# A change to a kernel

A Trainium2 kernel in raw Bass. Each change is traced through the code before it is run; then its result is given, and at the end why.

## The inputs

From the reference program:

~~~python
D_MODEL = 1024
BATCH = 1
SEQ = 256
DEPTH = 1
DEC_BATCH = 1
DEC_SEQ = 512
PAST_LEN = 128
GRID_W = 64
NA_WIDTH = D_MODEL // 2
NA_HEAD_DIM = 64
NA_HEADS = NA_WIDTH // NA_HEAD_DIM
NA_KH = 8
NA_KW = 16
NA_QB = 16
NA_KB = 32
RWKV_WIDTH = D_MODEL - NA_WIDTH
RWKV_HEAD_DIM = 64
RWKV_HEADS = RWKV_WIDTH // RWKV_HEAD_DIM
DECAY_LORA = 64
ICLR_LORA = 64
GATE_LORA = 128
RWKV_SPLITS = (RWKV_WIDTH, RWKV_WIDTH, RWKV_WIDTH, DECAY_LORA, DECAY_LORA, ICLR_LORA, ICLR_LORA, GATE_LORA)
RWKV_IN = sum(RWKV_SPLITS)
IN_WIDTH = 3 * NA_WIDTH + RWKV_IN
N_GROUPS = 4
EXPERTS_PER_GROUP = 8
N_EXPERTS = N_GROUPS * EXPERTS_PER_GROUP
EXPERT_HIDDEN = 512
TOP_K_IN_GROUP = 2
MOE_BLOCK = 256
NORM_EPS = 1e-6
LNX_EPS = 64e-5
MASK_VALUE = -1e30
kernel_name = 'hybrid_na_rwkv7_hmoe_encoder'
~~~

The reference program's inputs, by name, type and shape:

~~~text
x_prompt: float32 [1, 256, 1024]
x_sample: float32 [1, 512, 1024]
c_prompt: float32 [1, 1024]
c_sample: float32 [1, 1024]
ada_w: float32 [1, 1024, 6144]
ada_b: float32 [1, 6144]
norm1_g: float32 [1, 1024]
norm2_g: float32 [1, 1024]
w_in: float32 [1, 1024, 3456]
na_rpb: float32 [1, 8, 15, 31]
rwkv_mu: float32 [1, 2, 1920]
rwkv_w0: float32 [1, 2, 512]
rwkv_w2: float32 [1, 2, 64, 512]
rwkv_a0: float32 [1, 2, 512]
rwkv_a2: float32 [1, 2, 64, 512]
rwkv_g2: float32 [1, 128, 512]
rwkv_kk: float32 [1, 512]
rwkv_ka: float32 [1, 512]
rwkv_rk: float32 [1, 8, 64]
rwkv_lnx_g: float32 [1, 512]
rwkv_lnx_b: float32 [1, 512]
w_out: float32 [1, 1024, 1024]
router_g_w: float32 [1, 1024, 4]
router_g_b: float32 [1, 4]
router_e_w: float32 [1, 1024, 32]
router_e_b: float32 [1, 32]
exp_w1: float32 [1, 32, 1024, 512]
exp_w3: float32 [1, 32, 1024, 512]
exp_w2: float32 [1, 32, 512, 1024]
final_g: float32 [1024]
~~~

## The kernel

This version passes the check below. Parts that the changes do not touch are left out, as marked.

~~~python
from contextlib import ExitStack
import numpy as np
import concourse.bass as bass
import concourse.mybir as mybir
f32 = mybir.dt.float32
f16 = mybir.dt.float16
i32 = mybir.dt.int32
u32 = mybir.dt.uint32
ALU = mybir.AluOpType
ACT = mybir.ActivationFunctionType
AX = mybir.AxisListType.X
P = 128
D = 1024
KD = D // P
# ... lines 15 to 17 left out
TOK = NT * P
W = 512
HD = 64
NH = W // HD
NPAIR = NH // 2
GW = 64
QB, KB = 16, 32
# ... lines 25 to 31 left out
MAX_OVER = 2 * TOK // BLK
# ... lines 33 to 41 left out
        self.eng, self.sem, self.n = eng, sem, 0
# ... lines 43 to 48 left out
    def link(self, ins):
        self.wait(self.done(ins))
def constants():
# ... lines 52 to 58 left out
    seen = [np.concatenate([j < t, j <= t], 1), np.concatenate([j >= t, j > t], 1)]
# ... lines 60 to 66 left out
    before = np.zeros((P, P), np.float32)
# ... lines 68 to 72 left out
    mask = np.zeros((3, P, KB), np.float32)
    for kind, n in enumerate((0, 1, 3)):
        cols = n * QB + qc
        start = np.clip(n * QB - QB // 2, 0, GW - KB)
        win = np.clip(cols - 8, 0, GW - 16)
        kc = start + np.arange(KB)
# ... lines 79 to 90 left out
def band(n):
    return min(max(n * QB - QB // 2, 0), GW - KB)
def build(nc, A, O, upto=7):
    ctx = ExitStack()
    with ctx:
        sems = {}
        def sem(name):
            if name not in sems:
                sems[name] = nc.alloc_semaphore(name=name)
            return sems[name]
        def dram(name, shape, dt=f32):
            return nc.dram_tensor(name, shape, dt, kind="Internal").ap()
        ARENA = 53200
        arena = ctx.enter_context(nc.sbuf_tensor("arena", [P, ARENA], f32))
        top = [0]
        def take(n):
            at = top[0]
            top[0] += n
            assert top[0] <= ARENA, top[0]
            return arena[:, at:at + n]
        bank = [ctx.enter_context(nc.psum_tensor(f"bank{i}", [P, 512], f32))[:, :] for i in range(8)]
        v_dram = dram("v_scratch", [TOK, W])
        dir_dram = dram("direction_scratch", [2, 3, NT, P, W])
        h2_dram = dram("h2_scratch", [TOK, D])
# ... lines 115 to 117 left out
        ident = take(P)
        eps = take(2)
        modp = take(6 * D)
        catT = take(KD * TOK).rearrange("p (c t) -> p c t", c=KD)
        hT = catT
        base5 = top[0]
        ident16 = take(P // 2).bitcast(f16)
        kk_row, ka_row, rk_row, lg_row, lb_row = (take(W) for _ in range(5))
# ... lines 126 to 129 left out
        base4 = top[0]
        qT = take(NPAIR * TOK).rearrange("p (c t) -> p c t", c=NPAIR)
        kT = take(NPAIR * TOK).rearrange("p (c t) -> p c t", c=NPAIR)
        base3 = top[0]
        top[0] = base3
        adaw = [take(KD * 512).rearrange("p (k n) -> p k n", k=KD) for _ in range(2)]
        NWIN = 3
        winb = [take(KD * P).rearrange("p (k n) -> p k n", k=KD) for _ in range(NWIN)]
        lz = take(3 * TOK).rearrange("p (c t) -> p c t", c=3)
# ... lines 139 to 143 left out
        at_rkv = top[0]
        top[0] = base5 + P // 2 + 5 * W
        xb = [take(D) for _ in range(2)]
        hb = [take(D) for _ in range(2)]
# ... lines 148 to 150 left out
        adab = [take(512) for _ in range(2)]
        zs = [take(TOK) for _ in range(2)]
        top[0] = at_rkv
        x_tile = [A["x_sample"][0, t * P:(t + 1) * P, :] for t in range(NT_S)] + \
                 [A["x_prompt"][0, t * P:(t + 1) * P, :] for t in range(NT_P)]
        ada_v = A["ada_w"][0].rearrange("(k p) n -> p k n", p=P)
        win_v = A["w_in"][0].rearrange("(k p) n -> p k n", p=P)
# ... lines 158 to 164 left out
        def sp_phase1(sp):
            small = [(ident, A["c_ident"]), (eps, A["c_eps"]), (ident16, A["c_ident16"]),
                     (kk_row, A["rwkv_kk"][0].partition_broadcast(P)), (ka_row, A["rwkv_ka"][0].partition_broadcast(P)),
                     (rk_row, A["rwkv_rk"][0].partition_broadcast(P)), (lg_row, A["rwkv_lnx_g"][0].partition_broadcast(P)),
                     (lb_row, A["rwkv_lnx_b"][0].partition_broadcast(P)),
                     (n1_row, A["norm1_g"][0].partition_broadcast(P)), (sel, A["c_sel"]), (mu[:, :, 0:2], A["mu"]),
                     (cT, A["c_cols"])]
            sp.dma_start(small[-1][0], small[-1][1]).then_inc(sem("consts_in"), 16)
            def wide(i):
# ... lines 174 to 177 left out
                if kind == "ada":
                    sp.dma_start(adaw[i % 2], ada_v[:, :, c * 512:(c + 1) * 512]).then_inc(s, 16)
                    sp.dma_start(adab[i % 2][0:1, :], A["ada_b"][0:1, c * 512:(c + 1) * 512]).then_inc(s, 16)
# ... lines 181 to 212 left out
        def act_phase1(act):
# ... lines 214 to 222 left out
            def rms(t):
# ... lines 224 to 227 left out
                own.done(nc.scalar.activation(stat[:, t, 1:2], stat[:, t, 0:1], ACT.Sqrt, bias=eps[:, 0:1]))
# ... lines 229 to 235 left out
            for i, (kind, c, _) in enumerate(order):
                b0, b1 = bank[4 + i % 2], bank[6 + i % 2]
                act.wait_ge(sem("proj_mm"), i + 1)
                if kind in "qk":
                    dst = qT if kind == "q" else kT
                    s = float(HD) ** -0.5 if kind == "q" else 1.0
                    for lo, hi, src in ((0, T_S, b0), (T_S, TOK, b1[:, 0:T_P])):
# ... lines 243 to 247 left out
                else:
# ... lines 249 to 254 left out
                    nc.scalar.mul(dst[:, T_S:TOK], b1[:, 0:T_P], mu[:, c, 2:3]).then_inc(sem("proj_act"), 1)
# ... lines 256 to 280 left out
        def dve_phase1(dve):
            own = Own(dve, sem("dve_own"))
            dve.wait_ge(sem("consts_in"), 16 * 12)
            own.link(nc.vector.tensor_tensor(mu[:, :, 2], mu[:, :, 0], mu[:, :, 1], ALU.add))
            nc.vector.tensor_scalar(mu[:, :, 2], mu[:, :, 2], -1.0, 1.0, ALU.mult, ALU.add).then_inc(sem("mu_ready"), 1)
            n = 0
            for m in range(2):
                for g in range(2):
                    for hf in range(2):
# ... lines 290 to 293 left out
                        else:
                            ins = nc.vector.scalar_tensor_tensor(dst, bank[n % 2], 1.0, n1_row[:, hf * 512:(hf + 1) * 512],
                                                                 ALU.add, ALU.mult)
# ... lines 297 to 302 left out
            for t in range(NT):
# ... lines 304 to 310 left out
                nc.vector.tensor_tensor(hb[t % 2], hb[t % 2], rows[:, group(t), 0, :], ALU.add).then_inc(sem("h_ready"), 1)
# ... lines 312 to 314 left out
            for i, (kind, c, _) in enumerate(order):
# ... lines 316 to 322 left out
                own.done(nc.vector.scalar_tensor_tensor(dst[:, 1:T_S], b0[:, 0:T_S - 1], mu[:, c, 0:1], dst[:, 1:T_S], ALU.mult, ALU.add))
                k = own.done(nc.vector.scalar_tensor_tensor(dst[:, T_S + 1:TOK], b1[:, 0:T_P - 1], mu[:, c, 0:1], dst[:, T_S + 1:TOK], ALU.mult, ALU.add))
                own.wait(k)
                nc.vector.scalar_tensor_tensor(dst[:, 0:T_S - 1], b0[:, 1:T_S], mu[:, c, 1:2], dst[:, 0:T_S - 1], ALU.mult, ALU.add).then_inc(sem("z_ready"), 1)
                nc.vector.scalar_tensor_tensor(dst[:, T_S:TOK - 1], b1[:, 1:T_P], mu[:, c, 1:2], dst[:, T_S:TOK - 1], ALU.mult, ALU.add).then_inc(sem("z_ready"), 1)
                if c < ZLORA and i >= 4:
                    dve_z_evac(dve, i - 1)
        def pe_phase1(pe):
# ... lines 331 to 347 left out
                for g in range(2):
                    for hf in range(2):
                        if n >= 2:
                            pe.wait_ge(sem("row_ready"), n - 1)
                        c = m * 2 + hf
                        nc.tensor.matmul(bank[n % 2], sel[:, g, :], modp[:, c * 512:(c + 1) * 512], start=True, stop=True).then_inc(sem("row_mm"), 1)
                        n += 1
            for t in range(NT):
                pe.wait_ge(sem("h_ready"), t + 1)
                for hf in range(2):
                    if t:
                        pe.wait_ge(sem("hT_act" if hf == 0 else "hT_dve"), t)
                    for k in range(4):
                        ins = nc.tensor.transpose(bank[2 + hf][:, k * P:(k + 1) * P], hb[t % 2][:, (hf * 4 + k) * P:(hf * 4 + k + 1) * P], ident)
                    ins.then_inc(sem("hT_mm"), 1)
            pe.wait_ge(sem("hT_act"), NT)
            pe.wait_ge(sem("hT_dve"), NT)
            def z_transposes(i):
                pe.wait_ge(sem("z_ready"), 2 * i + 2)
                if i >= 5:
                    pe.wait_ge(sem("z_act"), i - 4)
                    pe.wait_ge(sem("z_dve"), i - 4)
                for t in range(NT):
                    dst = bank[i % 2][:, t * P:(t + 1) * P] if t < NT_S else bank[2 + i % 2][:, (t - NT_S) * P:(t - NT_S + 1) * P]
                    ins = nc.tensor.transpose(dst, zs[i % 2][:, t * P:(t + 1) * P], ident)
                ins.then_inc(sem("z_tr"), 1)
            for i, (kind, c, _) in enumerate(order):
                pe.wait_ge(sem(f"win_in{i % NWIN}"), 16 * (i // NWIN + 1))
                if i >= 2:
                    pe.wait_ge(sem("proj_act"), 2 * (i - 1))
                    if order[i - 2][0] == "z":
                        pe.wait_ge(sem("z_ready"), 2 * (i - 1))
                for k in range(KD):
                    nc.tensor.matmul(bank[4 + i % 2], winb[i % NWIN][:, k, :], hT[:, k, 0:T_S], start=(k == 0), stop=(k == KD - 1))
                    ins = nc.tensor.matmul(bank[6 + i % 2][:, 0:T_P], winb[i % NWIN][:, k, :], hT[:, k, T_S:TOK], start=(k == 0), stop=(k == KD - 1))
                ins.then_inc(sem("proj_mm"), 1)
                if 4 <= i <= 15:
                    z_transposes(i - 1)
                if i >= TMOD:
                    if i == TMOD:
                        pe.wait_ge(sem("z_act"), 12)
                        pe.wait_ge(sem("z_dve"), 12)
                    mod(i - TMOD + 4, i - TMOD + 4)
            pe.wait_ge(sem("wide_in0"), 32 * (NCHUNK // 2 + 1))
            pe.wait_ge(sem("mod_ready"), NCHUNK)
            pe.wait_ge(sem("z_act"), 12)
            pe.wait_ge(sem("z_dve"), 12)
            for t in range(NT):
                if t >= 2:
                    pe.wait_ge(sem("v_ready"), t - 1)
                for k in range(KD):
                    ins = nc.tensor.matmul(bank[2 + t % 2], hT[:, k, t * P:(t + 1) * P], adaw[0][:, k, :], start=(k == 0), stop=(k == KD - 1))
                ins.then_inc(sem("v_mm"), 1)
        GR = [T_S // GW, T_P // GW]
        TOFF = [0, T_S]
        top[0] = base3
        w_lora = take(5 * W).rearrange("p (j c) -> p j c", j=5)
        lrow = take(4 * W).rearrange("p (j c) -> p j c", j=4)
        nrm = take(NT * NH)
        bias = take(3 * NH * 8 * KB).rearrange("p (k h c) -> p k h c", k=3, h=NH)
        window = take(3 * KB).rearrange("p (k c) -> p k c", k=3)
        at_lz = base3 + 2 * KD * 512 + NWIN * KD * P
        assert top[0] <= at_lz
        top[0] = at_lz + 3 * TOK
        sq2 = take(W)
        bon = take(W)
        at_band = top[0]
        sg = catT.rearrange("p c t -> p (c t)").rearrange("p (b d q c) -> p b d q c", b=2, d=2, q=3)
        top[0] = at_band
        vb = [take(W) for _ in range(2)]
        top[0] = base3
        vb += [take(W) for _ in range(NQB * 3 - 3)]
        assert top[0] <= base3 + 9 * W
        top[0] = at_lz + 3 * TOK
        vb.append(take(W))
        def band_load(sp, g, n):
            for m in range(GR[g]):
                r0 = TOFF[g] + m * GW + band(n)
                s = m // 4 if g == 0 else 2
                sp.dma_start(vband(n, s)[32 * (m % 4):32 * (m % 4) + 32, :], v_dram[r0:r0 + KB, :]).then_inc(sem(f"band_in{g}{n}"), 16)
# ... lines 428 to 441 stand in the diff
            band_load(sp, 0, 0)
            for t in range(NT):
                sp.wait_ge(sem("key_ready"), t + 1)
                sp.dma_start(dir_dram[:, :, t].rearrange("d q p c -> p (d q) c"), sg[:, t % 2].rearrange("p d q c -> p (d q) c")).then_inc(sem(f"sig_out{t % 2}"), 16)
            sp.wait_ge(sem("sig_out0"), 16 * NT // 2)
# ... lines 447 to 453 stand in the diff
                pool.wait_ge(sem("kk_raw"), t + 1)
                if t:
                    pool.wait_ge(sem("kk_sum"), t)
                nc.gpsimd.tensor_tensor(sq2, kkn[:, t, :], kkn[:, t, :], ALU.mult).then_inc(sem("kk_sq"), 1)
                if t:
                    bonus_terms(pool, own, t - 1)
            bonus_terms(pool, own, NT - 1)
        def bonus_terms(pool, own, t):
            pool.wait_ge(sem("key_ready"), t + 1)
            if t:
                pool.wait_ge(sem("bonus_read"), t)
            nc.gpsimd.tensor_tensor(bon, sg[:, t % 2, 0, 2, :], sg[:, t % 2, 1, 2, :], ALU.add).then_inc(sem("keys_added"), 1)
            pool.wait_ge(sem("keys_added"), t + 1)
            own.link(nc.gpsimd.tensor_tensor(bon, bon, rkv[:, 0, t, :], ALU.mult))
            nc.gpsimd.tensor_tensor(bon, bon, rk_row, ALU.mult).then_inc(sem("bonus_ready"), 1)
        def act_phase2(act):
            nc.scalar.activation(lz[:, 0, :], lz[:, 0, :], ACT.Tanh).then_inc(sem("lz_act"), 1)
            nc.scalar.activation(lz[:, 2, :], lz[:, 2, :], ACT.Sigmoid).then_inc(sem("lz_act"), 1)
            for t in range(NT):
                act.wait_ge(sem("pre_ready"), 4 * t + 4)
                nc.scalar.activation(sg[:, t % 2, :, 0:2, :], sg[:, t % 2, :, 0:2, :], ACT.Sigmoid).then_inc(sem("sig_ready"), 1)
                act.wait_ge(sem("lora_mm"), 5 * t + 5)
                nc.scalar.copy(gate[:, t, :], bank[4]).then_inc(sem("gate_ready"), 1)
            act.wait_ge(sem("kk_sum"), NT)
# ... lines 478 to 483 stand in the diff
                    if t:
                        if j < 4:
                            pe.wait_ge(sem("pre_ready"), 4 * (t - 1) + j + 1)
                        else:
                            pe.wait_ge(sem("gate_ready"), t)
                    c = 2 if j == 4 else j % 2
                    nc.tensor.matmul(bank[j], lz[:, c, t * P:(t + 1) * P], w_lora[:, j, :], start=True, stop=True).then_inc(sem("lora_mm"), 1)
        def dve_phase2(dve):
            own = Own(dve, sem("dve_own2"))
            dve.wait_ge(sem("lora_in"), 16 * 9)
            def key_sum(t):
                dve.wait_ge(sem("kk_sq"), t + 1)
                nc.vector.reduce_sum(nrm[:, t * NH:(t + 1) * NH], sq2.rearrange("p (h c) -> p h c", h=NH), AX).then_inc(sem("kk_sum"), 1)
            def before_sigmoid(t):
                if t >= 2:
                    dve.wait_ge(sem(f"sig_out{t % 2}"), 16 * (t // 2))
                    dve.wait_ge(sem("keys_added"), t - 1)
                for j in range(4):
                    dve.wait_ge(sem("lora_mm"), 5 * t + j + 1)
                    nc.vector.tensor_tensor(sg[:, t % 2, j // 2, j % 2, :], bank[j], lrow[:, j, :], ALU.add).then_inc(sem("pre_ready"), 1)
            def bonus_sum(t):
                dve.wait_ge(sem("bonus_ready"), t + 1)
                nc.vector.reduce_sum(bonus[:, t, :], bon.rearrange("p (h c) -> p h c", h=NH), AX).then_inc(sem("bonus_read"), 1)
            before_sigmoid(0)
            for t in range(NT):
                if t == 0:
                    before_sigmoid(1)
                key_sum(t)
                dve.wait_ge(sem("sig_ready"), t + 1)
                keys = [sg[:, t % 2, d, 2, :] for d in range(2)]
                for d in range(2):
                    own.done(nc.vector.scalar_tensor_tensor(keys[d], sg[:, t % 2, d, 1, :], -1.0, ka_row, ALU.add, ALU.mult))
                own.wait(own.n - 1)
                own.done(nc.vector.scalar_tensor_tensor(keys[0], keys[0], 1.0, rkv[:, 1, t, :], ALU.add, ALU.mult))
                own.wait(own.n)
                nc.vector.scalar_tensor_tensor(keys[1], keys[1], 1.0, rkv[:, 1, t, :], ALU.add, ALU.mult).then_inc(sem("key_ready"), 1)
                if 1 <= t < NT - 1:
                    before_sigmoid(t + 1)
                if t:
                    bonus_sum(t - 1)
            bonus_sum(NT - 1)
            dve.wait_ge(sem("kk_root"), 1)
            own.link(nc.vector.tensor_scalar(nrm, nrm, 1e-12, None, ALU.max))
            own.link(nc.vector.reciprocal(nrm, nrm))
            for t in range(NT):
                k3 = kkn[:, t, :].rearrange("p (h c) -> p h c", h=NH)
                s3 = nrm[:, t * NH:(t + 1) * NH].unsqueeze(2).to_broadcast([P, NH, HD])
                nc.vector.tensor_tensor(k3, k3, s3, ALU.mult)
            dve.wait_ge(sem("bias_in"), 16 * 4)
            mask_bias(0)
        def mask_bias(k):
# ... lines 535 to 545 stand in the diff
        def sp_phase3(sp):
            for g in range(2):
                for n in range(NQB):
                    if (g, n) != (0, 0):
                        band_load(sp, g, n)
        def pool_phase3(pool):
# ... lines 552 to 575 stand in the diff
                                   bank[5 + (j // 2) % 2][:, 0:GR[g] * QB].rearrange("p (r c) -> p r c", c=QB)).then_inc(sem("o_ready"), 1)
        def dve_phase3(dve):
            own = Own(dve, sem("dve_own3"))
            def inverse(i):
                nq = GR[items[i][0]] * QB
                dve.wait_ge(sem("p_exp"), i + 1)
                nc.vector.reciprocal(pinv[0:nq, i:i + 1], psum_row[0:nq, i:i + 1]).then_inc(sem("p_inv"), 1)
# ... lines 583 to 599 stand in the diff
                    hp = slice(64 * (h % 2), 64 * (h % 2) + 64)
                    if i >= 3:
# ... lines 602 to 619 stand in the diff
                    pe.wait_ge(sem("pT_ready"), j + 1)
                    if h == 0 and (g, n) != (0, 0):
                        pe.wait_ge(sem(f"band_in{g}{n}"), 16 * GR[g])
                    if j >= 4 and h % 2 == 0:
                        pe.wait_ge(sem("o_ready"), j // 2 - 1)
                    for s in range(2 - g):
                        ins = nc.tensor.matmul(bank[5 + (j // 2) % 2][hp, 0:nq], vband(n, 2 if g else s)[:, h * HD:(h + 1) * HD],
                                               pT[j % 2][:, s * P:s * P + nq], start=(s == 0), stop=(s == 1 - g))
                    ins.then_inc(sem("o_mm"), 1)
        top[0] = base4
        tri = take(2 * P).rearrange("p (d c) -> p d c", d=2)
        midc = take(4).rearrange("p (d c) -> p d c", d=2)
        seen = take(2 * 512).rearrange("p (d c) -> p d c", d=2)
        pairm = take(P)
        sgw = [take(3 * W).rearrange("p (q c) -> p q c", q=3) for _ in range(2)]
        cin, cinv = take(W), take(W)
        tok_ar = take(2 * W).rearrange("p (q c) -> p q c", q=2)
        tok_bk = [take(2 * W).rearrange("p (q c) -> p q c", q=2) for _ in range(2)]
        bkT = take(2 * W).rearrange("p (q j c) -> p q j c", q=2, j=NPAIR)
        arT = take(2 * W).rearrange("p (q j c) -> p q j c", q=2, j=NPAIR)
        ar4 = take(NPAIR * 512).rearrange("p (j c) -> p j c", j=NPAIR)
        Lb = take(NH * 3 * P).rearrange("p (h r c) -> p h r c", h=NH, r=3)
        Lk = take(NPAIR * 512).rearrange("p (j c) -> p j c", j=NPAIR)
        inv = take(NH * 192).bitcast(f16).rearrange("p (h c) -> p h c", h=NH)
        cme = take(8).rearrange("p (j m) -> p j m", m=2)
        cend = take(W).rearrange("p (j c) -> p j c", j=NPAIR)
        state = [take(W) for _ in range(2)]
        stp = [take(W).rearrange("p (j c) -> p j c", j=NPAIR) for _ in range(2)]
        rhs, u0, res = kk_row, ka_row, rk_row
        u1 = res
        rhs16, res16 = take(W // 2).bitcast(f16), take(W // 2).bitcast(f16)
        yacc = catT[:, 4:8, :].rearrange("p c t -> p (c t)").rearrange("p (t c) -> p t c", t=NT)
        IA, IR, IB, IK = range(4)
        steps = [(d, t) for i in range(NT_S) for d, t in ((0, i), (1, NT_S - 1 - i))] + \
                [(d, t) for i in range(NT_P) for d, t in ((0, NT_S + i), (1, NT - 1 - i))]
        fresh = (0, 1, 2 * NT_S, 2 * NT_S + 1)
        def tok(n, q):
            return tok_ar[:, q, :] if q in (IA, IR) else tok_bk[n % 2][:, q - IB, :]
        def hcol(h):
            return slice(h * HD, (h + 1) * HD)
        def lcol(h, r, d):
            at = (h % 2) * 256 + (r ^ d) * P
            return slice(at, at + P)
        ACT_HEADS, DVE_HEADS = (0, 2, 3, 5, 7), (1, 4, 6)
        def wait_level(eng, n, l, h):
            name, heads = ("inv_act", ACT_HEADS) if h in ACT_HEADS else ("inv_dve", DVE_HEADS)
            eng.wait_ge(sem(name), (LEVELS * n + l) * len(heads) + heads.index(h) + 1)
        def levels_out(eng, n):
            wait_level(eng, n, LEVELS - 1, ACT_HEADS[-1])
            wait_level(eng, n, LEVELS - 1, DVE_HEADS[-1])
        STEPS = len(steps)
        def sp_phase4(sp):
            for dst, src in ((tri, A["c_tri"]), (midc, A["c_mid"]), (seen, A["c_seen"]), (pairm, A["c_pair"])):
                sp.dma_start(dst, src).then_inc(sem("consts4_in"), 16)
            for n, (d, t) in enumerate(steps):
                if n >= 2:
                    sp.wait_ge(sem("mid_mm"), n - 1)
                    sp.wait_ge(sem("atok_ready"), n - 1)
                    sp.wait_ge(sem("ktok_ready"), n - 1)
                sp.dma_start(sgw[n % 2], dir_dram[d, :, t].rearrange("q p c -> p q c")).then_inc(sem(f"sig_in{n % 2}"), 16)
            sp.wait_ge(sem("y_ready"), STEPS)
            for dst, src in ((sel5, A["c_sel"]), (n2_row, A["norm2_g"][0].partition_broadcast(P))):
                sp.dma_start(dst, src).then_inc(sem("sel5_in"), 16)
            sp.dma_start(wout, A["w_out"][0].rearrange("(k p) n -> p k n", p=P)).then_inc(sem("wout_in"), 16)
            sp.wait_ge(sem("wout_in"), 16)
        def pool_phase4(pool):
            own = Own(pool, sem("pool_own4"))
            nc.gpsimd.memset(ar4, 0.0).then_inc(sem("zero4"), 1)
            nc.gpsimd.memset(yacc, 0.0).then_inc(sem("zero4"), 1)
            pool.wait_ge(sem("consts4_in"), 64)
            def rows(n):
                t = steps[n][1]
                pool.wait_ge(sem(f"sig_in{n % 2}"), 16 * (n // 2 + 1))
                if n >= 2:
                    pool.wait_ge(sem("st_mm"), n - 1)
                last = own.done(nc.gpsimd.tensor_tensor(tok(n, IB), kkn[:, t, :], sgw[n % 2][:, 1, :], ALU.mult))
                if n:
                    pool.wait_ge(sem("tr_mm"), 4 * n)
                pool.wait_ge(sem("exps"), 3 * n + 2)
                own.wait(last)
# ... lines 700 to 702 left out
            def together(n, q):
                for hh in range(2):
                    hp = slice(64 * hh, 64 * hh + 64)
# ... lines 706 to 735 left out
        def tiles_of(g):
            return slice(0, NT_S) if g == 0 else slice(NT_S, NT)
# ... lines 738 to 747 left out
        def scale_shift(eng, own, g):
# ... lines 749 to 752 left out
            own.link(eng.tensor_tensor(yacc[:, ts], yacc[:, ts], lb_row.unsqueeze(1).to_broadcast([P, nt, W]), ALU.add))
            own.link(eng.tensor_tensor(yacc[:, ts], yacc[:, ts], rkv[:, 2, ts], ALU.add))
            eng.tensor_tensor(gate[:, ts], gate[:, ts], yacc[:, ts], ALU.mult).then_inc(sem("rec_tok"), 1)
        def act_phase4(act):
# ... lines 757 to 759 left out
            def decays(n, part):
                if part == 0:
# ... lines 762 to 765 left out
                    nc.scalar.activation(cinv, bank[1], ACT.Exp, scale=DECAY).then_inc(sem("exps"), 1)
                elif part == 1:
                    nc.scalar.activation(cin, bank[1], ACT.Exp, scale=-DECAY).then_inc(sem("exps"), 1)
                elif part == 2:
                    act.wait_ge(sem("cex_ready"), n + 1)
                    nc.scalar.activation(sgw[n % 2][:, 0, :], sgw[n % 2][:, 0, :], ACT.Exp, scale=-DECAY).then_inc(sem("exps"), 1)
                elif part == 3:
                    act.wait_ge(sem("mid_mm"), n + 1)
                    nc.scalar.activation(cme, bank[3][:, 0:8].rearrange("p (j m) -> p j m", m=2), ACT.Exp, scale=-DECAY).then_inc(sem("cme_ready"), 1)
            for part in range(4):
                decays(0, part)
            for n, (d, t) in enumerate(steps):
# ... lines 778 to 792 left out
                for l in range(LEVELS):
# ... lines 794 to 805 left out
                    if n == N0 + 3 and l == 4:
                        act.wait_ge(sem("y_var"), NT_S)
                        nc.scalar.activation(nrm_of(0), nrm_of(0), ACT.Sqrt, scale=1.0 / HD, bias=eps[:, 1:2]).then_inc(sem("y_root"), 1)
            u0_out(STEPS - 1)
            n = 0
            for m, to, which in MODS[:3]:
                for g in range(2):
                    for hf in range(2):
# ... lines 814 to 816 left out
                        if n == 8:
                            act.wait_ge(sem("y_var"), NT_S + 1)
                            nc.scalar.activation(nrm_of(1), nrm_of(1), ACT.Sqrt, scale=1.0 / HD, bias=eps[:, 1:2]).then_inc(sem("y_root"), 1)
                        act.wait_ge(sem("row5_mm"), n + 1)
                        cols = slice(hf * 512, hf * 512 + 512)
                        nc.scalar.activation(to[:, g, cols] if which is None else to[:, g, which, cols], bank[6 + n % 2], ACT.Copy,
                                             bias=1.0 if which == 1 else 0.0).then_inc(sem("row5_ready"), 1)
# ... lines 824 to 828 left out
        def dve_phase4(dve):
# ... lines 830 to 836 left out
            def residual16(n):
                own.wait(own.n)
                dve.wait_ge(sem("nu_mm"), n + 1)
                nc.vector.scalar_tensor_tensor(res16, bank[0], U_SCALE, res, ALU.mult, ALU.add).then_inc(sem("res16_ready"), 1)
            def solution(n):
                dve.wait_ge(sem("du_mm"), n + 1)
                nc.vector.scalar_tensor_tensor(u1, bank[1], 1.0 / U_SCALE, u0, ALU.mult, ALU.add).then_inc(sem("u1_ready"), 1)
            def advance(n):
                d, t = steps[n]
                dve.wait_ge(sem("st_mm"), n + 1)
                own.link(nc.vector.tensor_tensor(state[d], bank[3], stp[n % 2].rearrange("p j c -> p (j c)"), ALU.add))
# ... lines 848 to 851 left out
                nc.vector.tensor_tensor(yacc[:, t, :], bank[2], yacc[:, t, :], ALU.add).then_inc(sem("y_ready"), 1)
# ... lines 853 to 864 left out
            for n, (d, t) in enumerate(steps):
# ... lines 866 to 894 left out
                for l in range(LEVELS):
# ... lines 896 to 909 left out
                    if n == N0 + 1 and l < NT_S:
                        own.done(nc.vector.reduce_sum(nrm4[:, l * NH:(l + 1) * NH], yacc[:, l].rearrange("p (h c) -> p h c", c=HD), AX))
# ... lines 912 to 914 left out
                    if n == N0 + 3 and l < NT_S:
                        dve.wait_ge(sem("y_squared"), l + 1)
                        nc.vector.reduce_sum(nrm4[:, l * NH:(l + 1) * NH], rkv[:, 0, l].rearrange("p (h c) -> p h c", c=HD), AX).then_inc(sem("y_var"), 1)
# ... lines 918 to 926 left out
            own.link(nc.vector.reduce_sum(nrm_of(1), y_of(1), AX))
# ... lines 928 to 930 left out
            nc.vector.reduce_sum(nrm_of(1), rkv[:, 0, NT_S:].rearrange("p t (h c) -> p (t h) c", c=HD), AX).then_inc(sem("y_var"), 1)
# ... lines 932 to 941 left out
        def pe_phase4(pe):
# ... lines 943 to 989 left out
            for n, (d, t) in enumerate(steps):
# ... lines 991 to 993 left out
                for q, s in ((IB, "btok_ready"), (IR, "rtok_ready"), (IK, "ktok_ready"), (IA, "atok_ready")):
                    pe.wait_ge(sem(s), n + 1)
                    for j in range(NPAIR):
                        ins = nc.tensor.transpose(bank[4 + q][:, j * P:(j + 1) * P], tok(n, q)[:, j * P:(j + 1) * P], ident)
# ... lines 998 to 1067 left out
            for m, _, _ in MODS[:3]:
# ... lines 1069 to 1075 left out
            for t in range(NT):
                pe.wait_ge(sem("rec_tok"), 1 if t < NT_S else 2)
                for j in range(NPAIR):
                    ins = nc.tensor.transpose(bank[t][:, j * P:(j + 1) * P], gate[:, t, j * P:(j + 1) * P], ident)
                ins.then_inc(sem("rec_tr"), 1)
        top[0] = base5
# ... lines 1082 to 1085 left out
        base6 = top[0]
# ... lines 1087 to 1089 left out
        for at in (ARENA - WEXP, ARENA - 2 * WEXP, P + 2):
            top[0] = at
# ... lines 1092 to 1094 left out
        assert top[0] == base5
        w1_v = A["exp_w1"][0].rearrange("e (k p) n -> e p k n", p=P)
        w3_v = A["exp_w3"][0].rearrange("e (k p) n -> e p k n", p=P)
        w2_v = A["exp_w2"][0].rearrange("e (k p) n -> e p k n", p=P)
        def one(ap, e):
            return ap[bass.ds(e, 1)].rearrange("o p k n -> p (o k) n")
        top[0] = ARENA - 2 * WEXP + KH * D
        wout = take(KD * D).rearrange("p (k n) -> p k n", k=KD)
        assert top[0] <= ARENA - WEXP
        top[0] = ARENA - 2 * WEXP + KH * D - 2 * D
        assert top[0] >= base4
        g1_row = take(2 * D).rearrange("p (g d) -> p g d", g=2)
        top[0] = ARENA - WEXP
        ss_row = take(4 * D).rearrange("p (g m d) -> p g m d", g=2, m=2)
        assert top[0] <= ARENA - WEXP + KH * D
        n2_row = take(D)
        sel5 = take(3 * P).rearrange("p (g c) -> p g c", g=3)
        top[0] = base6
        h2T = [take(D).rearrange("p (k c) -> p k c", k=KD) for _ in range(2)]
        sq5 = take(D)
        zero = take(512)
        before, ones = take(P), take(P)
        sel5g = take(2 * P).rearrange("p (g c) -> p g c", g=2)
        h2 = [take(D) for _ in range(2)]
# ... lines 1119 to 1124 left out
        gm, gsum, m1, m2, pk = (take(NT) for _ in range(5))
        og, tg = (take(NT * NG).rearrange("p (t g) -> p t g", g=NG) for _ in range(2))
        s8, t8, o1, o2 = (take(NT * 8).rearrange("p (t e) -> p t e", e=8) for _ in range(4))
        e1, e2, both, slot_f, lsel = (take(NT * NE).rearrange("p (t e) -> p t e", e=NE) for _ in range(5))
        tilebase = take((NT + 1) * NE).rearrange("p (t e) -> p t e", e=NE)
        over, incl, incl2, o32, excl = (take(NE) for _ in range(5))
        lst = take(2)
        lst_i = take(2).bitcast(i32)
        assert top[0] <= ARENA - 2 * WEXP + KH * D - 2 * D, top[0]
        def sp_phase5(sp):
            sp.wait_ge(sem("zero5"), 1)
            sp.dma_start(slot_dram.rearrange("(p n) o -> p (n o)", p=P), zero.bitcast(i32)[:, 0:NBLK * BLK // P]).then_inc(sem("slots_zero"), 16)
            for dst, src in ((sel5g, A["c_sel"][:, 0:2, :]), (before, A["c_before"]),
                             (ones, A["c_ones"]), (rw, A["router_w"]), (rb, A["router_b"].partition_broadcast(P)),
                             (expert_row, A["c_expert"]), (first_row, A["c_first"]), (fall_row, A["c_fall8"]),
                             (place, A["c_place"]), (token_i, A["c_token"])):
# ... lines 1141 to 1173 left out
        def act_phase5(act):
            own = Own(act, sem("act_own5"))
            for t in range(NT):
# ... lines 1177 to 1180 left out
                own.done(nc.scalar.activation(stat5[:, t, 1:2], stat5[:, t, 0:1], ACT.Sqrt, bias=eps[:, 0:1]))
# ... lines 1182 to 1185 left out
            nc.scalar.activation(tg, tg, ACT.Exp).then_inc(sem("g_exp"), 1)
            act.wait_ge(sem("m_diff"), 1)
            nc.scalar.activation(m2, m2, ACT.Exp).then_inc(sem("m_exp"), 1)
# ... lines 1189 to 1195 left out
        def dve_phase5(dve):
# ... lines 1197 to 1199 left out
            def residual(t):
# ... lines 1201 to 1204 left out
                for hf in range(2):
                    cols = slice(hf * 512, hf * 512 + 512)
# ... lines 1207 to 1209 left out
                nc.vector.tensor_tensor(x2[:, t, :], x2[:, t, :], tmp, ALU.add).then_inc(sem("x2_ready"), 1)
            def norm(t):
# ... lines 1212 to 1214 left out
                nc.vector.tensor_tensor(h2[t % 2], h2[t % 2], ss_row[:, group(t), 0, :], ALU.add).then_inc(sem("h2_ready"), 1)
            def scores(t):
                dve.wait_ge(sem("router_mm"), t + 1)
                nc.vector.tensor_tensor(logit[:, t, :], bank[t % 2][:, 0:36], rb, ALU.add).then_inc(sem("logit_ready"), 1)
# ... lines 1219 to 1232 left out
            def first_max(one_hot, top_v, values, tmp, width):
                shape = [P, NT, width]
                own.link(nc.vector.tensor_reduce(top_v, values, AX, ALU.max))
                own.link(nc.vector.tensor_tensor(tmp, values, b(top_v, shape), ALU.is_equal))
                own.link(nc.vector.tensor_tensor(tmp, tmp, fall_row[:, 0:width].unsqueeze(1).to_broadcast(shape), ALU.mult))
                own.link(nc.vector.tensor_reduce(pk, tmp, AX, ALU.max))
# ... lines 1239 to 1244 left out
            own.link(nc.vector.tensor_reduce(s8, lsel.rearrange("p t (g e) -> p t e g", g=NG), AX, ALU.add))
            first_max(o1, m1, s8, t8, EPG)
            own.link(nc.vector.scalar_tensor_tensor(s8, o1, -1e30, s8, ALU.mult, ALU.add))
# ... lines 1248 to 1250 left out
            nc.vector.tensor_reduce(gsum, tg, AX, ALU.add).then_inc(sem("m_diff"), 1)
            dve.wait_ge(sem("m_exp"), 1)
            own.link(nc.vector.tensor_scalar(m1, m2, 1.0, None, ALU.add))
# ... lines 1254 to 1259 left out
            nc.vector.tensor_tensor(both, e1, e2, ALU.add).then_inc(sem("hits_ready"), 1)
# ... lines 1261 to 1263 left out
            for t in range(NT):
                own.link(nc.vector.tensor_tensor(tilebase[:, t + 1, :], tot[:, t, :], tilebase[:, t, :], ALU.add))
            cnt = tilebase[:, NT, :]
            own.link(nc.vector.tensor_scalar(over, cnt, float(BLK), None, ALU.is_gt))
            for k in range(2, TOK // BLK):
                own.link(nc.vector.scalar_tensor_tensor(over, cnt, float(BLK * k), over, ALU.is_gt, ALU.add))
            own.link(nc.vector.tensor_copy(incl, over))
            a, c = incl, incl2
            for s in (1, 2, 4, 8, 16):
                own.done(nc.vector.tensor_copy(c[:, 0:s], a[:, 0:s]))
                own.link(nc.vector.tensor_tensor(c[:, s:NE], a[:, s:NE], a[:, 0:NE - s], ALU.add))
                a, c = c, a
            own.link(nc.vector.tensor_tensor(excl, a, over, ALU.subtract))
            own.link(nc.vector.tensor_scalar(over, excl, float(NE - 1), float(BLK), ALU.add, ALU.mult))
            own.link(nc.vector.tensor_tensor(over, over, first_row, ALU.subtract))
            own.link(nc.vector.tensor_tensor(slot_f, bank[2][:, 0:NT * NE].rearrange("p (t e) -> p t e", e=NE), tilebase[:, 0:NT, :], ALU.add))
            own.link(nc.vector.scalar_tensor_tensor(lsel, slot_f, float(BLK), over.unsqueeze(1).to_broadcast([P, NT, NE]), ALU.is_ge, ALU.mult))
            own.link(nc.vector.tensor_tensor(slot_f, slot_f, lsel, ALU.add))
            own.link(nc.vector.tensor_tensor(slot_f, slot_f, first_row.unsqueeze(1).to_broadcast([P, NT, NE]), ALU.add))
            for k, one in enumerate((e1, e2)):
                own.link(nc.vector.tensor_tensor(one, one, slot_f, ALU.mult))
                own.link(nc.vector.tensor_reduce(pk, one, AX, ALU.add))
# ... lines 1286 to 1292 left out
            own.link(nc.vector.tensor_reduce(lst[:, 0:1], o32, AX, ALU.add))
            own.link(nc.vector.tensor_copy(lst[:, 1:2], a[:, NE - 1:NE]))
            nc.vector.tensor_copy(lst_i, lst).then_inc(sem("list_ready"), 1)
        def pe_phase5(pe):
            for t in range(NT + 2):
# ... lines 1298 to 1305 left out
                if t >= 2:
# ... lines 1307 to 1310 left out
                    for hf in range(2):
                        if j:
                            pe.wait_ge(sem("h2T_ready"), 2 * (j - 1) + hf + 1)
                        for k in range(4):
                            kk = 4 * hf + k
                            ins = nc.tensor.transpose(bank[6 + hf][:, k * P:(k + 1) * P], h2[j % 2][:, kk * P:(kk + 1) * P], ident)
# ... lines 1317 to 1332 left out
        top[0] = base6
# ... lines 1334 to 1336 left out
        idx_c = [take(1).bitcast(i32) for _ in range(LOOP)]
        xg = [take(D) for _ in range(2)]
        xT = [take(KD * BLK).rearrange("p (k c) -> p k c", k=KD) for _ in range(2)]
        sil, hid = take(HALF), take(HALF)
        hidT = take(HALF).rearrange("p (c n t) -> p c n t", c=2, n=2)
        yb = [take(HID) for _ in range(2)]
        top6 = top[0]
        assert top6 <= ARENA - 2 * WEXP
# ... lines 1345 to 1353 left out
            def sem(self, name):
                return sem(name)
# ... lines 1356 to 1362 left out
            def sem(self, name):
                return sem("over_" + name)
# ... lines 1365 to 1470 left out
        def pe_phase6(pe):
            for name in ("xT_mm", "h1_mm", "h3_mm", "hidT_mm", "y_mm6"):
                pe.sem_inc(sem(name), CREDIT)
            def rows(c):
# ... lines 1475 to 1479 left out
                for j in range(KD):
                    ins = nc.tensor.transpose(bank[0][:, j * BLK:(j + 1) * BLK], xg[c.s][0:BLK, j * P:(j + 1) * P], ident[0:BLK, 0:BLK])
                ins.then_inc(c.sem("xT_mm"), 1)
            def body(c, after=None):
# ... lines 1484 to 1499 left out
                for j in range(2):
                    ins = nc.tensor.transpose(bank[5][:, j * P:(j + 1) * P], hid[:, j * P:(j + 1) * P], ident)
# ... lines 1502 to 1517 left out
        top[0] = base6
        ya = [[take(D) for _ in range(2)] for _ in range(2)]
        sq7 = take(D)
        yo = [take(D) for _ in range(2)]
# ... lines 1522 to 1524 left out
        def sp_phase7(sp):
            sp.dma_start(f_row, A["final_row"].partition_broadcast(P)).then_inc(sem("final_in"), 16)
# ... lines 1527 to 1538 left out
        def act_phase7(act):
# ... lines 1540 to 1546 left out
            for t in range(NT):
# ... lines 1548 to 1551 left out
                own.done(nc.scalar.activation(stat7[:, t, 1:2], stat7[:, t, 0:1], ACT.Sqrt, bias=eps[:, 0:1]))
                if t + 2 < NT:
                    first_row(t + 2)
        def dve_phase7(dve):
            own = Own(dve, sem("dve_own7"))
            dve.wait_ge(sem("final_in"), 16)
            def join(t):
# ... lines 1559 to 1561 left out
                own.link(nc.vector.scalar_tensor_tensor(a, b, wts[:, t, 1:2], a, ALU.mult, ALU.add))
                nc.vector.tensor_tensor(a, a, g2_row[:, group(t), :], ALU.mult).then_inc(sem("joined0"), 1)
                dve.wait_ge(sem("joined0"), t + 1)
                nc.vector.tensor_tensor(x2[:, t, :], x2[:, t, :], a, ALU.add).then_inc(sem("joined"), 1)
# ... lines 1566 to 1576 left out
        def run_phase(sp=None, pool=None, act=None, dve=None, pe=None):
# ... lines 1578 to 1592 left out
def layout(inputs):
# ... lines 1594 to 1600 left out
    qc, kc = np.arange(QB)[None, :, None, None], np.arange(KB)[None, None, None, :]
    bias = np.stack([pad[:, m - i + 7, kc + off - qc + 15 + 16] for off in (0, -8, -16)])
    a["bias"] = np.ascontiguousarray(bias.reshape(3, NH, P, 8 * KB).transpose(0, 2, 1, 3))
# ... lines 1604 to 1609 left out
def program(nc, inputs, upto=7):
    arrays = {f"in_{k}": v for k, v in layout(inputs).items()}
    A = {k[3:]: nc.dram_tensor(k, v.shape, mybir.dt.from_np(v.dtype), kind="ExternalInput").ap() for k, v in arrays.items()}
    O = [nc.dram_tensor("y_prompt", (1, T_P, D), f32, kind="ExternalOutput").ap(),
         nc.dram_tensor("y_sample", (1, T_S, D), f32, kind="ExternalOutput").ap()]
    build(nc, A, O, upto)
# ... lines 1616 to 1623 left out
~~~

## The check

Each version is built for the chip and then run in the instruction-level simulator with its race detector on. The run must end, and the outputs must be finite and agree with the reference within bounds. A version can fail by a data race, a semaphore race, a deadlock, NaN or inf, wrong values, a read of memory that it has not written, or a refusal by the build. The simulator fills memory that was never written with NaN and refuses most reads of bytes that still belong to an earlier tile.

## Change 1, to the kernel above

~~~diff
--- before.py
+++ after.py
@@ -428,14 +428,14 @@
         def vband(n, s):
             return vb[2 * n + s] if s < 2 else vb[2 * NQB + n]
         def sp_phase2(sp):
-            sp.wait_ge(sem("lora_zero"), 1)
+            sp.dma_start(w_lora[:, 4, :], A["rwkv_g2"][0]).then_inc(sem("lora_in"), 16)
+            for d in range(2):
+                sp.dma_start(lrow[:, 2 * d, :], A["rwkv_w0"][0, d].partition_broadcast(P)).then_inc(sem("lora_in"), 16)
+                sp.dma_start(lrow[:, 2 * d + 1, :], A["rwkv_a0"][0, d].partition_broadcast(P)).then_inc(sem("lora_in"), 16)
             for d in range(2):
                 half = slice(d * 64, d * 64 + 64)
                 sp.dma_start(w_lora[half, 2 * d, :], A["rwkv_w2"][0, d]).then_inc(sem("lora_in"), 16)
                 sp.dma_start(w_lora[half, 2 * d + 1, :], A["rwkv_a2"][0, d]).then_inc(sem("lora_in"), 16)
-                sp.dma_start(lrow[:, 2 * d, :], A["rwkv_w0"][0, d].partition_broadcast(P)).then_inc(sem("lora_in"), 16)
-                sp.dma_start(lrow[:, 2 * d + 1, :], A["rwkv_a0"][0, d].partition_broadcast(P)).then_inc(sem("lora_in"), 16)
-            sp.dma_start(w_lora[:, 4, :], A["rwkv_g2"][0]).then_inc(sem("lora_in"), 16)
             sp.dma_start(window, A["c_window"]).then_inc(sem("bias_in"), 16)
             for k in range(3):
                 sp.dma_start(bias[:, k], A["bias"][k]).then_inc(sem("bias_in"), 16)
@@ -447,7 +447,10 @@
             sp.wait_ge(sem("sig_out1"), 16 * NT // 2)
             sp.wait_ge(sem("band_in00"), 16 * GR[0])
         def pool_phase2(pool):
-            nc.gpsimd.memset(w_lora[:, 0:4, :], 0.0).then_inc(sem("lora_zero"), 1)
+            for d in range(2):
+                other = slice(64 - d * 64, 128 - d * 64)
+                nc.gpsimd.memset(w_lora[other, 2 * d:2 * d + 2, :], 0.0).then_inc(sem("lora_zero"), 1)
+            pool.wait_ge(sem("lora_zero"), 2)
             own = Own(pool, sem("pool_own2"))
             for t in range(NT):
                 nc.gpsimd.tensor_tensor(kkn[:, t, :], rkv[:, 1, t, :], kk_row, ALU.mult).then_inc(sem("kk_raw"), 1)
@@ -478,6 +481,7 @@
             nc.scalar.activation(nrm, nrm, ACT.Sqrt).then_inc(sem("kk_root"), 1)
         def pe_phase2(pe):
             pe.wait_ge(sem("lora_in"), 16 * 9)
+            pe.wait_ge(sem("lora_zero"), 2)
             pe.wait_ge(sem("lz_act"), 2)
             for t in range(NT):
                 for j in range(5):
@@ -535,11 +539,14 @@
             b3 = bias[:, k].rearrange("p h (m c) -> p (h m) c", c=KB)
             return nc.vector.tensor_tensor(b3, b3, window[:, k, :].unsqueeze(1).to_broadcast([P, NH * 8, KB]), ALU.add)
         top[0] = at_lz
-        sc = [take(8 * KB) for _ in range(3)]
+        NSC = 6
+        AT, AO = 4, 6
+        sc = [take(8 * KB) for _ in range(NSC)]
         pT = [take(8 * KB) for _ in range(2)]
         items = [(g, n, h) for g in range(2) for n in range(NQB) for h in range(NH)]
         NI = len(items)
         nmax, psum_row, pinv = (take(NI) for _ in range(3))
+        assert top[0] <= at_lz + 3 * TOK
         KIND = [0, 1, 1, 2]
         def grid(ap, g, col, cols):
             return ap[:, TOFF[g]:TOFF[g] + GR[g] * GW].rearrange("p (r c) -> p r c", c=GW)[:, :, col:col + cols]
@@ -552,24 +559,24 @@
             for i, (g, n, h) in enumerate(items):
                 nq, nk = GR[g] * QB, GR[g] * KB
                 pool.wait_ge(sem("p_inv"), i + 1)
-                nc.gpsimd.tensor_scalar(sc[i % 3][0:nq, 0:nk], sc[i % 3][0:nq, 0:nk], pinv[0:nq, i:i + 1], None, ALU.mult).then_inc(sem("p_ready"), 1)
+                nc.gpsimd.tensor_scalar(sc[i % NSC][0:nq, 0:nk], sc[i % NSC][0:nq, 0:nk], pinv[0:nq, i:i + 1], None, ALU.mult).then_inc(sem("p_ready"), 1)
         def act_phase3(act):
-            for i in range(NI + 3):
+            for i in range(NI + AO):
                 if i < NI:
                     g, n, h = items[i]
                     nq, nk = GR[g] * QB, GR[g] * KB
                     act.wait_ge(sem("s_max"), i + 1)
-                    nc.scalar.activation(sc[i % 3][0:nq, 0:nk], sc[i % 3][0:nq, 0:nk], ACT.Exp, bias=nmax[0:nq, i:i + 1],
+                    nc.scalar.activation(sc[i % NSC][0:nq, 0:nk], sc[i % NSC][0:nq, 0:nk], ACT.Exp, bias=nmax[0:nq, i:i + 1],
                                          accum_out=psum_row[0:nq, i:i + 1]).then_inc(sem("p_exp"), 1)
-                if 2 <= i < NI + 2:
-                    j = i - 2
+                if AT <= i < NI + AT:
+                    j = i - AT
                     n_t = 256 if items[j][0] == 0 else 64
                     act.wait_ge(sem("pT_mm"), j + 1)
                     if j >= 2:
                         act.wait_ge(sem("o_mm"), j - 1)
                     nc.scalar.copy(pT[j % 2][:, 0:n_t], bank[3 + j % 2][:, 0:n_t]).then_inc(sem("pT_ready"), 1)
-                if i >= 3 and i % 2 == 0:
-                    j = i - 3
+                if i >= AO and (i - AO) % 2 == 1:
+                    j = i - AO
                     g, n, h = items[j]
                     act.wait_ge(sem("o_mm"), j + 1)
                     nc.scalar.copy(grid(catT[:, h // 2, :], g, n * QB, QB),
@@ -583,17 +590,17 @@
             for i, (g, n, h) in enumerate(items):
                 nq, nk = GR[g] * QB, GR[g] * KB
                 dve.wait_ge(sem("s_mm"), i + 1)
-                if i >= 3:
-                    dve.wait_ge(sem("pT_mm"), i - 2)
-                own.link(nc.vector.tensor_tensor(sc[i % 3][0:nq, 0:nk], bank[i % 3][0:nq, 0:nk], bias[0:nq, KIND[n], h, 0:nk], ALU.add))
-                nc.vector.tensor_reduce(nmax[0:nq, i:i + 1], sc[i % 3][0:nq, 0:nk], AX, ALU.max, negate=True).then_inc(sem("s_max"), 1)
+                if i >= NSC:
+                    dve.wait_ge(sem("pT_mm"), i - NSC + 1)
+                own.link(nc.vector.tensor_tensor(sc[i % NSC][0:nq, 0:nk], bank[i % 3][0:nq, 0:nk], bias[0:nq, KIND[n], h, 0:nk], ALU.add))
+                nc.vector.tensor_reduce(nmax[0:nq, i:i + 1], sc[i % NSC][0:nq, 0:nk], AX, ALU.max, negate=True).then_inc(sem("s_max"), 1)
                 if i:
                     inverse(i - 1)
                 if i in (4, 10):
                     own.link(mask_bias(1 if i == 4 else 2))
             inverse(NI - 1)
         def pe_phase3(pe):
-            for i in range(NI + 3):
+            for i in range(NI + AO):
                 if i < NI:
                     g, n, h = items[i]
                     nq, nk = GR[g] * QB, GR[g] * KB
@@ -602,18 +609,18 @@
                         pe.wait_ge(sem("s_max"), i - 2)
                     nc.tensor.matmul(bank[i % 3][0:nq, 0:nk], qT[hp, h // 2, TOFF[g] + n * nq:TOFF[g] + (n + 1) * nq], grid(kT[hp, h // 2, :], g, band(n), KB),
                                      start=True, stop=True).then_inc(sem("s_mm"), 1)
-                if 2 <= i < NI + 2:
-                    j = i - 2
+                if AT <= i < NI + AT:
+                    j = i - AT
                     g = items[j][0]
                     nq = GR[g] * QB
                     pe.wait_ge(sem("p_ready"), j + 1)
                     if j >= 2:
                         pe.wait_ge(sem("pT_ready"), j - 1)
                     for s in range(2 - g):
-                        ins = nc.tensor.transpose(bank[3 + j % 2][:, s * P:s * P + nq], sc[j % 3][0:nq, s * P:(s + 1) * P], ident[0:nq, 0:nq])
+                        ins = nc.tensor.transpose(bank[3 + j % 2][:, s * P:s * P + nq], sc[j % NSC][0:nq, s * P:(s + 1) * P], ident[0:nq, 0:nq])
                     ins.then_inc(sem("pT_mm"), 1)
-                if i >= 3:
-                    j = i - 3
+                if i >= AO:
+                    j = i - AO
                     g, n, h = items[j]
                     nq = GR[g] * QB
                     hp = slice(64 * (h % 2), 64 * (h % 2) + 64)
~~~

### Trace

1. The hunks, in order.
 - sp_phase2: drops the `lora_zero` wait. The g2 load and the four `lrow` loads now come before the four half-row `w_lora` loads. Semaphore `lora_in`.
 - pool_phase2: one memset of `w_lora[:, 0:4, :]` becomes two half-partition memsets, followed by `pool.wait_ge(sem("lora_zero"), 2)`.
 - pe_phase2: adds a wait for `lora_zero` at 2.
 - Phase 3 space: `sc` grows from 3 to 6 slots, constants AT=4 and AO=6 appear, and an assert is added.
 - pool, act, dve and pe in phase 3: `i % 3` on `sc` becomes `i % NSC`, transposes lag by 4 and output matmuls by 6, loops run to NI+6, and the slot guard becomes `pT_mm >= i - NSC + 1`.

2. Do the memsets and the unguarded DMAs touch the same bytes? For d=0, `other` is slice(64, 128) on rows j=0,1, and the DMAs write partitions 0:64 of rows 0,1. For d=1, `other` is slice(0, 64) on rows 2,3, and the DMAs write 64:128 of rows 2,3. Row 4 is written only by the g2 DMA, over all 128 partitions. Each byte of the five rows has exactly one writer, so the removed wait has no overlap left to order.

3. Does PE read only after all writers? `pe.wait_ge(sem("lora_in"), 16 * 9)` expects nine DMAs: 1 + 4 + 4 = 9, each adding 16, so the full total means all data landed. The zeroed halves are covered by `pe.wait_ge(sem("lora_zero"), 2)`, reached only when both memsets complete. DVE reads `lrow` after the same total of 144. All increments of `lora_zero` in the printed lines come from Pool, and both waits ask for the full total, so no partial count can satisfy them.

4. Legality of the memsets: Pool, SBUF destination, 64 partitions starting at 64 or 0, two contiguous rows of 512. The partition comes from dim 0, as the Trainium skill's SBUF page requires. The zeros also remain in the right place: matmul j uses lz chunk j%2, whose partitions d*64 to d*64+64 belong to direction d, and the other half of the weights must be zero.

5. Could the early loads hit phase 1 data? `w_lora` begins at `base3`, where `adaw[0]` lay, which PE's v matmuls read last. The lines of `run_phase` are left out. In the earlier code the Pool memset at the top of phase 2 wrote the same area with no wait of its own, and phase 2 activations on `lz` also start without waits. Those accesses need a boundary between phases, and each SP phase printed ends by waiting on its transfers. The new DMAs lean on that same boundary. No printed line shows them outside it.

6. Space. TOK = 512 + 256 = 768, so the region is 3*768 = 2304 words. New use: 6*256 = 1536, plus 2*256 = 512, plus 3*64 = 192, giving 2240 words, or 8960 bytes against 9216. The assert holds with 256 bytes to spare. The last `vb` begins at `at_lz + 3 * TOK`, so the band loads do not meet `pinv`. The band tiles at `base3` take 9 slots of W and stop before `nrm` and `bias`.

7. The sc ring. DVE at i=6 writes slot 0 and waits `pT_mm >= 1`, so transpose 0 is complete. At i=30 it waits for 25, meaning items 0 to 24, and item 24 was the previous holder of slot 0. At i=63 it waits for 58, so item 57 in slot 3 is finished. Transpose j itself waited `p_ready >= j+1`, behind Pool's `p_inv`, behind `p_exp`, so every earlier user of the slot is ordered through the chain. Do all readers use the new modulus? Pool, Exp, both DVE lines and `sc[j % NSC]` in the transpose do. `bank[i % 3]` stays, guarded by `s_max >= i - 2`, which is the reduction of item i-3 after its bank read.

8. The pT and bank 3/4 rings. Transpose j waits `pT_ready >= j-1`, so copy j-2 has left bank 3+j%2. Copy j waits `o_mm >= j-1`, so output matmul j-2 has read `pT[j%2]`. These guards depend on j, not on the lag, and remain exact at depth two.

9. Does the longer lag close a cycle? PE trip i issues S(i), T(i-4), O(i-6). ACT trip i issues exp(i), C(i-4), then an output copy. T(i-4) needs C(i-6) from ACT trip i-2; that trip needs S(i-2) (through exp(i-2)), T(i-6) and O(i-8), all in PE trip i-2 or earlier. T(i-4) also needs inverse(i-4), done in DVE trip i-3, which needs S(i-3) and T(i-9). O(i-6) needs C(i-6), again ACT trip i-2. C(i-4) needs O(i-6), issued in PE trip i after T(i-4), and O(i-6) does not need C(i-4). First trips: at i=4, T(0) waits p_ready 1, served by DVE trip 1; at i=6, O(0) waits pT_ready 1 from ACT trip 4. Every edge points backwards.

10. Output copies. ACT needs odd j: i=7 gives j=1, waiting `o_mm >= 2`; i=69 gives j=63, waiting 64. That makes 32 copies, one per head pair. O(4) waits `o_ready >= 1`, the copy of pair 0 made in ACT trip 7, before PE trip 10 needs it. A middle case: O(32), in PE trip 38, waits 15 copies, up to j=29 in ACT trip 35, itself fed by O(29) in PE trip 35. Banks 5 and 6 therefore alternate with no read against a write.

11. The tail. PE i=64..67 makes T(60) to T(63), and i=64..69 makes O(58) to O(63). `inverse(NI - 1)` supplies item 63 to Pool. ACT copies C(60) to C(63) at i=64..67. The counts of `pT_mm`, `o_mm`, `p_inv`, `p_ready` and `pT_ready` reach 64. For g=1, nk = 4*32 = 128, and the transpose reads just columns 0:128 of the 64 written rows, so leftovers from an earlier item in a slot are never read.

12. `mask_bias(1)` at i=4 precedes item 8, and `mask_bias(2)` at i=10 precedes item 24. Both stand in DVE order with links, untouched by the lag.

13. Weighing: the riskiest new accesses are the unguarded `w_lora` DMAs beside the memsets, closed by the disjoint halves and by the two PE waits. Next is the six-slot ring, closed by `pT_mm >= i - NSC + 1`. The phase boundary is the only unseen support. The forecast is a pass.

Verdict before the run: it passes the check (chance of passing: 92 in 100).

### Result

The version passed the check.

## Why change 1 passed

A near version failed with a data race:

~~~text
RaceCondition: Serialization hazard (Pool instruction with Q7 core 0 writing SBUF partitions 64-79 then Pool instruction with Q7 core 4 writing SBUF partitions 64-79): the earlier instruction is Pool instruction #6 and engine Pool is only synchronized with Pool instructions through #5 when the current instruction issues; two Q7 cores both reading, or both writing, the same 16 SBUF partitions at the same time can corrupt data and hang the Pool engine (seen on trn2 hardware). Make the Pool engine wait for the earlier instruction's completion before it issues the current one.
Earlier instruction:
[cut]
~~~

From that version to this one:

~~~diff
--- before.py
+++ after.py
@@ -451,4 +451,5 @@
                 other = slice(64 - d * 64, 128 - d * 64)
                 nc.gpsimd.memset(w_lora[other, 2 * d:2 * d + 2, :], 0.0).then_inc(sem("lora_zero"), 1)
+            pool.wait_ge(sem("lora_zero"), 2)
             own = Own(pool, sem("pool_own2"))
             for t in range(NT):
~~~

The fragile place is the Pool queue just after the split memsets. For d=0, `other = slice(64 - d * 64, 128 - d * 64)` is partitions 64 to 127. The Q7 cores are counted from the operand's start partition, so core 0 writes 64-79. The next full-width instruction, `nc.gpsimd.tensor_tensor(kkn[:, t, :], ...)`, starts at 0, so core 4 writes 64-79. The two outputs share no byte, but the rule in the message concerns two cores on the same 16 partitions, and Pool issue order does not hold one core back for another.

`pool.wait_ge(sem("lora_zero"), 2)` needs both memsets complete before that instruction issues. The near version differs only by lacking this line, and its message names exactly core 0 then core 4 on 64-79; the earlier instruction is the d=0 memset. The second memset covers 0 to 63 with cores 0 to 3, so it shares no partition with the first. The old memset of `w_lora[:, 0:4, :]` spanned all partitions from 0, so each core kept its own share.

The other risks close too: weight DMAs and memsets write disjoint halves, PE waits for both semaphores, and the six `sc` slots are freed by `pT_mm`.

On a chip. No chip run of this version is shown, and a pass in the simulator leaves that open.

The trace in hindsight. The forecast was right, but the trace never reached the core hazard: step 4 checked only legality ("64 partitions starting at 64 or 0"), and step 13 put the greatest risk on the DMAs. Steps 2, 3 and 7 to 11 recount correctly and close the DMA, ring and lag risks.

Step 5 is false in "each SP phase printed ends by waiting on its transfers": `sp_phase3` ends after `band_load` with no wait, and `sp_phase2` does not wait for `lora_in` or `bias_in`. Step 5 also rested on the left-out lines of `run_phase`; the pass settles that boundary for the simulator only.

To carry over. When a full-width Pool instruction is split into ones that start at another partition, map the Q7 cores from each start and check for a completion wait or an explicit drain before a later Pool instruction in which another core also writes the 16 partitions that the earlier one writes, or also reads those it reads, even on different bytes.
